# A change to a kernel

A Trainium2 kernel in raw Bass. Each change is traced through the code before it is run; then its result is given, and at the end why.

## The inputs

From the reference program:

~~~python
D_MODEL = 2048
BATCH = 1
SEQ = 256
DEPTH = 1
POOL_WIDTH = D_MODEL // 2
POOL_WINDOWS = (2, 4, 8, 16)
N_POOL_GROUPS = len(POOL_WINDOWS)
POOL_GROUP = POOL_WIDTH // N_POOL_GROUPS
N_Q_HEADS = 16
N_KV_HEADS = 4
GROUP = N_Q_HEADS // N_KV_HEADS
HEAD_DIM = D_MODEL // N_Q_HEADS
NSA_WIDTH = N_Q_HEADS * HEAD_DIM
KV_WIDTH = N_KV_HEADS * HEAD_DIM
CMP_BLOCK = 32
CMP_STRIDE = 16
CMP_HIDDEN = 2 * HEAD_DIM
SEL_BLOCK = 64
N_SEL = 16
WINDOW = 512
Q_BLOCK = 128
ROPE_THETA = 10000.0
EPS = 1e-6
NEG = -1e30
FORCE = 1e6
N_BRANCHES = 2
IN_SPLITS = (POOL_WIDTH, POOL_WIDTH, NSA_WIDTH, KV_WIDTH, KV_WIDTH, KV_WIDTH, KV_WIDTH,
             KV_WIDTH, KV_WIDTH, NSA_WIDTH, 3 * N_Q_HEADS)
D_IN = sum(IN_SPLITS)
HEAD_DIM_2 = 128
N_HEADS_A = D_MODEL // 256
N_KV_A = max(1, N_HEADS_A // 4)
N_HEADS_B = D_MODEL // 256
GRID_W = 64
NA_ROWS = 8
NA_COLS = 16
ROPE_AXIS_DIM = HEAD_DIM_2 // 2
D_FF = -(-(8 * D_MODEL) // (3 * 256)) * 256
NORM_EPS = 1e-6
def setup_inputs(seed=0):
    out = dict(first_inputs(seed))
    for name, value in second_inputs(seed + 1).items():
        if name != "x":
            out[name + "_2"] = value
    return out
def setup_inputs(seed=0):
    import zlib
    import numpy as np
    out = dict(_drawn_inputs(seed))
    spreads = {}
    factors = {'cmp_pe_k': 8.0,
     'cmp_w1_k': 3.286,
     'cmp_w2_k': 3.148,
     'cmp_pe_v': 7.384,
     'b_merge': 8.0,
     'b_ada_2': 3.214,
     'norm1_w_2': 8.0,
     'q_norm_w_2': 8.0,
     'k_norm_w_2': 8.0,
     'nat_rpb_2': 8.0,
     'norm2_w_2': 3.652}
    for name, (base, spread) in spreads.items():
        noise = np.random.default_rng([zlib.crc32(name.encode()), seed]).standard_normal(out[name].shape)
        drawn = base * np.exp(spread * noise) if base else spread * noise
        out[name] = __import__('jax').numpy.asarray(drawn.astype(out[name].dtype))
    for name, factor in factors.items():
        out[name] = (out[name] * factor).astype(out[name].dtype)
    return out
~~~

## The kernel

This version passes the check below. Parts that the changes do not touch are left out, as marked.

~~~python
from contextlib import ExitStack, contextmanager
import numpy as np
import concourse.bass as bass
from concourse import mybir
ALU = mybir.AluOpType
ACT = mybir.ActivationFunctionType
AX = mybir.AxisListType
F32 = mybir.dt.float32
F32R = mybir.dt.float32r
P = 128
S = 256
TB = S // P
D = 2048
KT = D // P
NC = 512
# ... lines 16 to 27 left out
NQ, NKV = 16, 4
# ... lines 29 to 32 left out
GRID_W, NA_ROWS, NA_COLS = 64, 8, 16
# ... lines 34 to 40 left out
T_K = D // 256
T_H = T_K // 2
T_Q = T_K // 4
PHASES = [
    ("kcvc", 2 * T_K), ("ks", T_K), ("kw", T_K), ("vs", T_K), ("cmp_k", 8), ("vw", T_K), ("cmp_v", 8), ("gbr", 1),
    ("q01", 2 * T_K), ("qup", 6 * T_K), ("nsa", 4 * 3 * T_K),
    ("merge1", 4 * (T_H + T_K)), ("out1", 4 * T_K),
    ("proj2", C_IN2 * T_K), ("gates2", 8 * T_K), ("merge2", 4 * 2 * T_H), ("out2", 4 * T_K),
    ("ff_first", 2 * T_K), ("ff", (FC - 1) * (2 * T_K + 4 * T_Q)), ("ff_last", 4 * T_Q),
]
T0, N_TILES = {}, 0
for _name, _n in PHASES:
    T0[_name] = N_TILES
    N_TILES += _n
CHUNKS = [
    ("kcvc", 2), ("ks", 1), ("kw", 1), ("vs", 1), ("cmp_k", 1), ("vw", 1), ("cmp_v", 1), ("gbr", 1),
    ("q01", 2), ("qup", 6), ("nsa", 12), ("merge1", 8),
    ("out1", 4), ("proj2", C_IN2), ("gates2", 8), ("merge2", 8), ("out2", 4),
    ("ff_first", 2), ("ff", 6 * (FC - 1)), ("ff_last", 4),
# ... lines 60 to 64 left out
ADA_TURN = {"proj": (12, 7), "nsa": (6, 4), "merge1": (18, 2), "proj2": (12, 4)}
# ... lines 66 to 88 left out
        self.sem, self.n, self.local = sem, 0, 0
# ... lines 90 to 101 left out
def build(nc, t):
    ctx = ExitStack()
    with ctx:
        K = 1024
# ... lines 106 to 113 left out
        def sem(name):
            return ctx.enter_context(nc.semaphore(name))
# ... lines 116 to 167 left out
        R = ADA + 20 * K
# ... lines 169 to 176 left out
        x1 = at("x1", R + 40 * K, [P, 4, TB, NC])
        fin1_b = at("fin1_b", R + 32 * K, [P, 4, NC])
        scale1_b = at("scale1_b", R + 16 * K, [P, 4, NC])
        shift1_b = at("shift1_b", R + 24 * K, [P, 4, NC])
        scale2_b = at("scale2_b", R + 8 * K, [P, 4, NC])
        shift2_b = at("shift2_b", R + 16 * K, [P, 4, NC])
        xw = at("xw", R + 56 * K, [P, 4, TB, NC])
        ya_hi = at("ya_hi", R, [P, 2, 4, S], F32R)
        yb_hi = at("yb_hi", R + 12 * K, [P, 2, 4, S], F32R)
        ya_lo = at("ya_lo", R + 56 * K, [P, 2, 4, S], F32R)
        yb_lo = at("yb_lo", R + 64 * K, [P, 2, 4, S], F32R)
        f_hi = at("f_hi", R, [P, 4, S], F32R)
        f_lo = at("f_lo", R + 4 * K, [P, 4, S], F32R)
        acc = at("acc", R + 8 * K, [P, 4, TB, NC])
        f2_hi = at("f2_hi", R + 56 * K, [P, 4, S], F32R)
        f2_lo = at("f2_lo", R + 60 * K, [P, 4, S], F32R)
        f_silu = at("f_silu", R + 24 * K, [P, TB, NC])
        f_act = at("f_act", R + 28 * K, [P, TB, NC])
        final_b = at("final_b", R + 32 * K, [P, 4, NC])
        xn = at("xn", SC, [P, 4, TB, NC])
        squares = at("squares", SC + 16 * K, [P, 2, NC])
        x0 = at("x0", R, [P, 4, TB, NC])
        ckT = at("ckT", SC, [P, 2, NKV, S])
        kbf = at("kbf", SC + 8 * K, [P, CMP_BLOCK, CMP_ROWS])
        kb_hi = at("kb_hi", SC + 16 * K, [P, CMP_BLOCK, CMP_ROWS], F32R)
        kb_lo = at("kb_lo", R, [P, CMP_BLOCK, CMP_ROWS], F32R)
        w2 = at("w2", SC + 8 * K, [P, 2, 2, HD])
        gbT = at("gbT", SC, [3 * NQ, S])
        kcr = at("kcr", SC + 10 * K, [N_CMP, NKV, HD])
        kct = at("kct", SC + 12 * K, [N_CMP, 4, NKV, HALF])
        hdn = at("hdn", SC + 24 * K, [CMP_ROWS, CMP_H])
        hdnT = at("hdnT", SC + 25 * K, [P, 2, 2, CMP_ROWS])
        prob = at("prob", SC, [P, 2, 4, S])
        rt = at("rt", SC, [P, 4, 4, HALF])
        kr1 = at("kr1", SC + 4 * K, [P, TB, 2, HD])
        pt = at("pt", SC + 8 * K, [P, 2, NC])
        qT = at("qT", SC + 12 * K, [P, 4, S])
        gT = at("gT", SC + 16 * K, [P, 4, S])
        qr = at("qr", SC + 20 * K, [P, TB, 4, HD])
        pcT = at("pcT", SC + 20 * K, [N_CMP, 2 * P])
        ot = at("ot", SC + 21 * K, [P, 2 * P])
        vg = at("vg", SC + 24 * K, [P, TB, 2, HD])
        vcg = at("vcg", SC + 26 * K, [N_CMP, HD])
        kT1 = at("kT1", R, [P, 2, S])
        gst1 = at("gst1", R + 2 * K, [P, TB, NC])
        vc = at("vc", R + 6 * K, [N_CMP, NKV, HD])
        band = at("band", R + 8 * K, [P, 4, TB, S])
        mix = at("mix", R + 16 * K, [P, 4, 2, POOL_G])
        poT = at("poT", SC, [P, 8, S])
        ya = at("ya", SC, [P, 4, TB, NC])
        ga = at("ga", SC + 16 * K, [P, TB, NC])
        gb = at("gb", SC + 20 * K, [P, TB, NC])
        ps = ctx.enter_context(nc.psum_tensor("ps", [P, 8, NC], F32))
        def pair(g):
            k = g.slot(2)
            return ps[:, 2 * k:2 * k + 2, :]
        raw_landed = [sem(f"raw_landed{k}") for k in range(RING)]
        hi_done, lo_done, tile_used = sem("hi_done"), sem("lo_done"), sem("tile_used")
        acc_free = sem("acc_free")
        half_done, half_free = sem("half_done"), sem("half_free")
        t_done, t_free = sem("t_done"), sem("t_free")
        ada_landed = [sem(f"ada_landed{k}") for k in range(ADA_RING)]
        ada_used, mod_kept = sem("ada_used"), sem("mod_kept")
        first_in = sem("first_in")
        x_in = [sem(f"x_in{c}") for c in range(4)]
        consts_in, c_in, c_ready = sem("consts_in"), sem("c_in"), sem("c_ready")
        norm_sq, norm_var, norm_std, rstd_ready = sem("norm_sq"), sem("norm_var"), sem("norm_std"), sem("rstd_ready")
        t_hi = sem("t_hi")
        proj_in = sem("proj_in")
        dve_chain, act_chain = sem("dve_chain"), sem("act_chain")
        ck_ready, kb_sum, kb_hi_done, kb_ready = sem("ck_ready"), sem("kb_sum"), sem("kb_hi_done"), sem("kb_ready")
        hdn_ready, hdnT_done, hdnT_ready, w2_in = sem("hdn_ready"), sem("hdnT_done"), sem("hdnT_ready"), sem("w2_in")
        cmp_done, kc_roped, kcT_done, cmp_ready = sem("cmp_done"), sem("kc_roped"), sem("kcT_done"), sem("cmp_ready")
        gbr_turned = sem("gbr_turned")
        band_in, po_done, po_copied, z_done = sem("band_in"), sem("po_done"), sem("po_copied"), sem("z_done")
        y_pool_ready = sem("y_pool_ready")
        scale_in, x1_in, fin_in = sem("scale_in"), sem("x1_in"), sem("fin_in")
        gate_sum, gates_out, gates_back = sem("gate_sum"), sem("gates_out"), sem("gates_back")
# ... lines 255 to 261 stand in the diff
        out_ready, out_done = sem("out_ready"), sem("out_done")
        hss_ready, hstd = sem("hss_ready"), sem("hstd")
        bias_in, bias_used = sem("bias_in"), sem("bias_used")
        class Attention:
            def __init__(self, kind, groups, branches, t_groups):
                self.kind, self.groups, self.br, self.tg = kind, groups, branches, t_groups
                self.q_ready = sem(kind + "_q_ready")
                self.v_ready = sem(kind + "_v_ready")
                self.aux_done = sem(kind + "_aux_done")
                self.aux_free = sem(kind + "_aux_free")
                self.qk_done = sem(kind + "_qk_done")
                self.max_ready = sem(kind + "_max_ready")
                self.exp_done = sem(kind + "_exp_done")
                self.p_ready = sem(kind + "_p_ready")
                self.pv_done = sem(kind + "_pv_done")
                self.o_ready = sem(kind + "_o_ready")
                self.y_hi_done = sem(kind + "_y_hi_done")
                self.y_done = sem(kind + "_y_done")
                self.nh = 4 // branches
                self.units = [(tb, h0) for tb in range(TB) for h0 in range(0, 4, self.nh)]
            def keys(self, tb):
                return P * (tb + 1) if self.kind == "nsa" else S
            def rounds(self, tb):
                if self.kind != "nsa":
                    return [[(0, sb)] for sb in range(TB)]
                return [[(b, 0) for b in range(2)]] if tb == 0 else [[(b, sb) for sb in range(TB)] for b in range(2)]
        nsa = Attention("nsa", NKV, 2, 2 + 2 + 2 * 2 + 2 * 3)
        gqa = Attention("gqa", 2, 1, 2 + 4)
        na = Attention("na", 2, 1, 2 + 2 + 4)
        nsa.fill = (8, 1, 3, 4, 3, 2, 3)
        gqa.fill = (6, 2, 3, 3, 2)
        na.fill = (2, 2, 4, 4, 4)
        nsa.chunks, gqa.chunks, na.chunks = 3, 2, 2
        HALF0 = {"nsa": 0, "gqa": 3 * nsa.groups, "na": 3 * nsa.groups + 2 * gqa.groups}
        TG, n = {}, 0
        for name, k in (("norm1", 8), ("nsa", nsa.tg * nsa.groups), ("pool", 4), ("merged1", 8),
                        ("norm2", 8), ("gqa", gqa.tg * 2), ("na", na.tg * 2), ("merged2", 8),
                        ("norm3", 8), ("ff", 2 * FC)):
            TG[name] = n
            n += k
        TH, n = {}, 0
        for name, k in (("norm1", 8), ("pool", 4), ("merged1", 8), ("norm2", 8), ("merged2", 8), ("norm3", 8),
                        ("ff", 2 * FC)):
            TH[name] = n
            n += k
        ROUNDS = [(0, 0), (1, 0), (0, 1), (1, 1), (2, 0), (2, 1), (3, 0), (3, 1)]
        SUM0, SQ0 = {"norm2": 0, "norm3": 5, "tail": 10}, {"norm2": 0, "norm3": 16, "tail": 24}
        BLOCK0, VAR0, XN0 = {"norm2": 0, "norm3": 1, "tail": 2}, {"norm2": 0, "norm3": 2, "tail": 4}, {"norm2": 0, "norm3": 8}
        MERGED = [(c, tb) for c in range(4) for tb in range(TB)]
        CMP_COL = NC - 2 * HD // 8
        CH_NSA = 80
        def score(k, w):
            return ps[:, 2 + k // 2, (k % 2) * S:(k % 2) * S + w]
        class Fill:
            def __init__(self, k, step, chunk):
                self.k, self.step, self.chunk, self.at = k, step, chunk, 0
            def __call__(self, n):
                for _ in range(n):
                    if self.at % T_K == T_K - 1:
                        self.chunk(self.at // T_K)
                    self.step(self.k + self.at)
                    self.at += 1
        block = ctx.enter_context(nc.Block())
        @block.sync
        def _(sp):
            ws = t["ws"]
            x_chunks = t["x"].rearrange("(b p) (c n) -> c p b n", b=TB, c=4)
            for k in range(RING):
                sp.dma_start(x0[:, k], x_chunks[k]).then_inc(x_in[k], 16)
                sp.dma_start(raw[:, k, :], ws[k]).then_inc(raw_landed[k], 16)
            laps = N_TILES // RING
            with sp.Fori(1, laps) as i:
                for k in range(RING):
                    sp.wait_ge(lo_done, RING * i + (k + 1 - RING))
                    sp.dma_start(raw[:, k, :], ws[RING * i + k]).then_inc(raw_landed[k], 16)
            for tile in range(laps * RING, N_TILES):
                sp.wait_ge(lo_done, tile + 1 - RING)
                sp.dma_start(raw[:, tile % RING, :], ws[tile]).then_inc(raw_landed[tile % RING], 16)
            for tb in range(TB):
                for c in range(4):
                    sp.wait_ge(out_ready, 4 * tb + c + 1)
                    sp.dma_start(t["out"][tb * P:(tb + 1) * P, c * NC:(c + 1) * NC], xn[:, c, tb, :])\
                        .then_inc(out_done, 16)
            sp.wait_ge(out_done, 16 * 4 * TB)
        @block.gpsimd
        def _(pool):
            for dst, name in ((ident, "ident"), (n1T, "n1T")):
                pool.dma_start(dst[:], t[name]).then_inc(first_in, 16)
            for c in range(4):
                pool.wait_ge(x_in[c], 16)
            small = [(trig1, "trig1"), (trigc, "trigc"), (causal, "causal"),
                     (cmask, "cmask"), (cvalid, "cvalid"), (n1T_2, "n1T_2"), (n2T_2, "n2T_2"),
                     (peT, "peT"), (b_adaT, "b_adaT")]
            for dst, name in small:
                pool.dma_start(dst[:], t[name]).then_inc(consts_in, 16)
            assert len(small) == N_CONSTS
            pool.dma_start(cb[:], t["c"].partition_broadcast(P)).then_inc(c_in, 16)
            pool.dma_start(bias_c[:], t["b_merge"][0].partition_broadcast(P)).then_inc(bias_c_in, 16)
            wa = t["wa"]
            def load_ada(k):
                pool.wait_ge(ada_used, (k + (1 - ADA_RING)).n)
                pool.dma_start(ada[:, k.slot(ADA_RING), :], wa[k.n]).then_inc(ada_landed[k.slot(ADA_RING)], 16)
            for k in range(ADA_RING):
                pool.dma_start(ada[:, k, :], wa[k]).then_inc(ada_landed[k], 16)
            early = 3 * ADA_TURN["proj"][0] // ADA_RING + 1
            with pool.Fori(1, early) as i:
                for k in range(ADA_RING):
                    load_ada(At(k, ADA_RING, i))
            pool.wait_ge(kb_ready, 2)
            pool.dma_start(w2[:], t["w2"]).then_inc(w2_in, 16)
            with pool.Fori(early, ADA0["nsa"] // ADA_RING + 1) as i:
                for k in range(ADA_RING):
                    load_ada(At(k, ADA_RING, i))
            def rows_store(n, a, b):
                pool.wait_ge(rows_ready, n)
                pool.dma_start(t["rows"][a:b].rearrange("a (k p) -> (a k) p", p=P), rowsT[0:(b - a) * KT, :])\
                    .then_inc(rows_out, 16)
            def row(n):
                return t["rows"][n].rearrange("(c n) -> c n", c=4).partition_broadcast(P)
            n = ADA_TURN["nsa"][0]
            def nsa_loads(i, at_i):
                for k in range(n):
                    load_ada(at_i(ADA0["nsa"] + ADA_RING + k))
                for c in range(2):
                    pool.wait_ge(gate_sum, 2 * i + c + 1)
                    pool.dma_start(bias_c[:], t["b_merge"][2 * i + c + 1].partition_broadcast(P)).then_inc(bias_c_in, 16)
            with pool.Fori(0, nsa.groups - 1) as i:
                nsa_loads(i, lambda k: At(k, n, i))
            pool.wait_ge(nsa.q_ready, nsa.groups)
            pool.dma_start(band[:], t["band"]).then_inc(band_in, 16)
            pool.wait_ge(nsa.v_ready, nsa.groups)
            pool.dma_start(mix[:], t["mix"]).then_inc(band_in, 16)
            nsa_loads(nsa.groups - 1, lambda k: At(k + n * (nsa.groups - 1)))
            pool.wait_ge(nsa.y_done, len(nsa.units) * nsa.groups + 1)
            pool.dma_start(scale_b[:], t["pool_scale"].partition_broadcast(P)).then_inc(scale_in, 16)
            def gates_load(b, c, used):
                pool.wait_ge(gate_used, used)
                for w, dst in enumerate((ga, gb)):
                    pool.dma_start(dst[:], t["gates"][b, 2 * c + w]).then_inc(gates_back, 16)
            pool.wait_ge(gates_out, 16 * 9)
            n = ADA_TURN["merge1"][0] // 2
            for c in range(4):
                gates_load(0, c, c + 1)
                if c == 0:
                    pool.wait_ge(bias_c_in, 16 * 9)
                    pool.dma_start(trig2[:], t["trig2"]).then_inc(trig2_in, 16)
                    pool.dma_start(qkn[:], t["qkn"].partition_broadcast(P)).then_inc(trig2_in, 16)
                for k in range(n):
# ... lines 410 to 424 stand in the diff
            pool.wait_ge(mod_ready, 2)
            for g in range(2):
                for tb in range(TB):
                    u = TB * g + tb
                    if u:
                        pool.wait_ge(bias_used, u)
                    for half in range(2):
                        tr = 2 * tb + half
                        for h in range(4):
                            pool.dma_start(
                                na_bias[64 * half:64 * half + 64, h, :],
                                t["rpb"][4 * g + h, :, (ROWS - 1 - tr) * GRID_W:(2 * ROWS - 1 - tr) * GRID_W])\
                                .then_inc(bias_in, 16)
                    if u == 1:
                        pool.wait_ge(gates_out, 16 * 11)
                        pool.wait_ge(gqa.y_done, len(gqa.units) * gqa.groups + 1)
                        gates_load(1, 0, 5)
            pool.wait_ge(gates_out, 16 * 17)
            for c in range(1, 4):
                gates_load(1, c, 4 + c + 1)
            rows_store(2, 2, 6)
            pool.wait_ge(rows_out, 32)
            pool.wait_ge(na.y_done, TB * na.groups + 1)
# ... lines 448 to 455 stand in the diff
            chain = Count(act_chain)
            def link(ins):
                chain.on(ins)
                act.wait_ge(act_chain, chain.n)
            def split(k):
                act.wait_ge(raw_landed[k.slot(RING)], k.lap(RING, 16))
                if not (k.i is None and k.base < RING):
                    act.wait_ge(tile_used, (k + (1 - RING)).n)
                act.activation(w_hi[:, k.slot(RING), :], raw[:, k.slot(RING), :], ACT.Copy).then_inc(hi_done, 1)
            def steps(k, n, last=N_TILES):
                for j in range(n):
                    if (k + j).i is not None or (k + j).base + RING < last:
                        split(k + (j + RING))
            def t_copy(r, dst, src=None):
                act.wait_ge(t_done, (r + 1).n)
                act.activation(dst, ps[:, 4 + r.slot(2), :] if src is None else src, ACT.Copy).then_inc(t_free, 1)
            squared = [0]
            def square(c, tb, weighted=False):
                n = squared[0]
                if n >= 2:
                    act.wait_ge(sq_done, n - 1)
                squared[0] += 1
                act.activation(squares[:, n % 2], (xw if weighted else x1)[:, c, tb, :], ACT.Square,
                               accum_out=sums[:, tb, int(weighted), c:c + 1]).then_inc(sq_done, 1)
            def chunk_squares(name, c):
                act.wait_ge(x_sum, SUM0[name] + c + 1)
                for tb in range(TB):
                    square(c, tb)
                if name == "norm2":
                    act.wait_ge(xw_ready, c + 1)
                    for tb in range(TB):
                        square(c, tb, True)
            def last_squares(name, tb):
                act.wait_ge(x_sum, SUM0[name] + 3 + tb + 1)
                square(3, tb)
                if name == "norm2":
                    act.wait_ge(xw_ready, 3 + tb + 1)
                    square(3, tb, True)
            def std(name, tb):
                act.wait_ge(var_ready, VAR0[name] + tb + 1)
                v = inv_rms[:, tb, 0:2 if name == "norm2" else 1]
                act.activation(v, v, ACT.Sqrt).then_inc(std_ready, 1)
            def across(name, kp):
                def round_hi(q):
                    c, tb = ROUNDS[q]
                    r = TG[name] + q
                    act.wait_ge(t_done, r + 1)
                    act.activation(a_hi[:, 4 * c:4 * c + 4, tb * P:(tb + 1) * P],
                                   ps[:, 4 + r % 2, :].rearrange("p (k s) -> p k s", k=4), ACT.Copy).then_inc(t_hi, 1)
                last_squares(name, 0)
                split(At(kp))
                std(name, 0)
                split(At(kp + 1))
                round_hi(0)
                split(At(kp + 2))
                split(At(kp + 3))
                round_hi(1)
                last_squares(name, 1)
                std(name, 1)
                round_hi(2)
                round_hi(3)
                split(At(kp + 4))
                split(At(kp + 5))
                round_hi(4)
                split(At(kp + 6))
                round_hi(5)
                split(At(kp + 7))
                round_hi(6)
                round_hi(7)
                for k in range(kp + 8, kp + 12):
                    split(At(k))
            def attention(a, i, g, tg, k, gc):
                nu = len(a.units)
# ... lines 529 to 533 left out
                def from_halves(dst, c, f):
                    s = [rstd[:, tb:tb + 1] if nsa_ else 1.0 for tb in range(TB)]
                    act.wait_ge(half_done, (hc + c + 1).n)
                    act.activation(dst[:, 0], ps[:, 0, :], f, scale=s[0]).then_inc(half_free, 1)
                    act.wait_ge(tile_used, (k + (c + 1) * T_K).n)
                    act.activation(dst[:, 1], ps[:, 1, :], f, scale=s[1]).then_inc(acc_free, 1)
# ... lines 540 to 589 left out
                for j in range(nu + 1):
                    if j < nu:
                        w = a.keys(a.units[j][0])
                        act.wait_ge(a.max_ready, (u0 + j + 1).n)
                        for row in range(4):
                            e = act.activation(prob[:, j % 2, row, 0:w], score(row, w), ACT.Exp,
                                               bias=nms[:, row:row + 1], scale=1.0 if na_ else SCALE,
                                               accum_out=den[:, row:row + 1])
# ... lines 598 to 611 left out
                    if j:
# ... lines 613 to 621 left out
                        else:
                            act.wait_ge(a.pv_done, (u0 + j + 1).n)
                            dst = yb_hi if na_ else ya_hi
                            act.activation(dst[:, i, :, tb * P:(tb + 1) * P],
# ... lines 626 to 660 left out
            def hidden(n):
                name = ("cmp_k", "cmp_v")[n]
                steps(At(T0[name]), 8)
                act.wait_ge(tile_used, T0[name] + 8)
# ... lines 665 to 683 left out
            act.wait_ge(tile_used, T0["cmp_k"] + 8)
# ... lines 685 to 689 left out
            act.wait_ge(tile_used, T0["gbr"] + 1)
# ... lines 691 to 713 left out
            def rows_copy(n, rows):
                act.wait_ge(rows_turned, n)
                if n > 1:
                    act.wait_ge(rows_out, 16 * (n - 1))
# ... lines 718 to 727 left out
            k = T0["merge1"]
# ... lines 729 to 741 left out
            steps(At(k + T_K), T_H)
            for c in range(1, 4):
                k = T0["merge1"] + c * (T_K + T_H)
# ... lines 745 to 748 left out
                steps(At(k + 6), T_K + T_H - 6)
# ... lines 750 to 763 left out
            out_chunks("out1", "norm2", "proj2", "merged1")
# ... lines 765 to 772 left out
            for c in range(4):
                k = T0["merge2"] + c * 2 * T_H
                if c == 0:
                    steps(At(k), 2 * T_H)
# ... lines 777 to 782 left out
            out_chunks("out2", "norm3", "ff_first", "merged2")
            def act_hi(j, dst):
                for r in range(2):
                    tr = At(TG["ff"] + r + 2 * j.base, 2 * j.per, j.i)
                    act.wait_ge(t_done, (tr + 1).n)
                    act.activation(dst[:, 2 * r:2 * r + 2, :], ps[:, 4 + tr.slot(2), :], ACT.Copy).then_inc(t_hi, 1)
# ... lines 789 to 799 left out
            gate_silu(At(G0["ff_first"]), At(0))
            steps(At(T0["ff_first"] + T_K), T_K)
# ... lines 802 to 821 left out
        def _(dve):
# ... lines 823 to 850 left out
            def rope(src, dst, tmp, trig, bcast):
# ... lines 852 to 855 left out
                chain.on(dve.tensor_tensor(dst[0], tmp[0], tmp[1], ALU.subtract))
                chain.on(dve.tensor_tensor(dst[1], tmp[2], tmp[3], ALU.add))
# ... lines 858 to 860 left out
            def attention(a, i, g, k, gc, ada0=None, kept=None):
# ... lines 862 to 866 left out
                def merge_gate(c):
                    if nsa_ and c:
# ... lines 869 to 874 left out
                        dve.wait_ge(tile_used, (k + (c + 1) * T_K).n)
# ... lines 876 to 883 left out
                else:
# ... lines 885 to 892 left out
                    def rope_k(src, dst):
                        rope((src[:, :, 0:HALF], src[:, :, HALF:HD]), (dst[:, :, 0:HALF], dst[:, :, HALF:HD]),
# ... lines 895 to 902 left out
                    else:
                        q = proj[:, i].rearrange("p t (h d) -> p t h d", h=4)
                        k_ = proj[:, 2, :, i * HD:(i + 1) * HD]
                        for w, (x, dst, n) in enumerate(((q, qr[:], 4), (k_.unsqueeze(2), kr2[:].unsqueeze(2), 1))):
                            s = hss[:, :, 4 * w:4 * w + n]
                            link(dve.tensor_tensor(dst, x, x, ALU.mult))
                            link(dve.tensor_reduce(s, dst, AX.X, ALU.add))
# ... lines 910 to 912 left out
                            link(dve.tensor_tensor(dst, x, s.unsqueeze(3).to_broadcast([P, TB, n, HD]), ALU.mult))
                            link(dve.tensor_tensor(dst, dst, qkn[:, w].unsqueeze(1).unsqueeze(1)
# ... lines 915 to 922 left out
                for j in range(nu + 1):
# ... lines 924 to 979 left out
                    if j:
# ... lines 981 to 983 left out
                        dst = {"nsa": (y_hi, y_lo), "gqa": (ya_hi, ya_lo), "na": (yb_hi, yb_lo)}[a.kind]
                        hi, lo = (d[:, i, h0:h0 + a.nh, tb * P:(tb + 1) * P] for d in dst)
# ... lines 986 to 1029 left out
            def block_sum(n, half):
                src = ckT[:, n].rearrange("p h (m l) -> p h m l", l=CMP_STRIDE)[:, :, half:half + N_CMP, :]
                ls = slice(half * CMP_STRIDE, (half + 1) * CMP_STRIDE)
                dst = kbf[:, ls, :].rearrange("p l (h m) -> p h m l", h=NKV)
                for h in range(NKV):
                    chain.on(dve.tensor_tensor(dst[:, h], src[:, h],
# ... lines 1036 to 1082 left out
            def both(row):
                return row.unsqueeze(1).to_broadcast([P, TB, NC])
# ... lines 1085 to 1099 left out
            def gate_part(blk, c, k, n, g, gate):
                dve.wait_ge(gates_back, 32 * c + 32 * (4 * blk + 1))
                dve.wait_ge(tile_used, k + n)
# ... lines 1103 to 1108 left out
            n = ADA_TURN["merge1"][0] // 2
            for c in range(4):
                k, g = T0["merge1"] + c * (T_K + T_H), G0["merge1"] + 2 * c
                a0, m0 = At(ADA0["merge1"] + n * c), n * (c % 2)
# ... lines 1113 to 1139 left out
                steps(At(k + T_K), T_H, a0 + 6, 3, m0 + 6)
                gate_part(0, c, k, T_K + T_H, g + 1, ga)
                merged_sum(c, g)
                if c % 2:
                    keep_modulation(At(ADA0["merge1"] + n * (c - 1)), 2 * n, At(KEPT0["merge1"] + c // 2))
            dve.wait_ge(x1_in, 32)
# ... lines 1146 to 1163 left out
            def across(name, kc, g, kp, add, spread, spare=lambda n: None):
                shift, which = (shift1_b, 1) if name == "norm2" else (shift2_b, 0)
                def normed(q):
                    c, tb = ROUNDS[q]
                    x = xn[:, c, tb, :]
                    dve.scalar_tensor_tensor(out=x, in0=x, scalar=inv_rms[:, tb, which:which + 1], in1=shift[:, c],
                                             op0=ALU.mult, op1=ALU.add).then_inc(xn_ready, 1)
                def round_lo(q):
                    c, tb = ROUNDS[q]
                    r = TG[name] + q
                    cols = slice(tb * P, (tb + 1) * P)
                    dve.wait_ge(t_hi, TH[name] + q + 1)
                    dve.tensor_tensor(a_lo[:, 4 * c:4 * c + 4, cols], ps[:, 4 + r % 2, :].rearrange("p (k s) -> p k s", k=4),
                                      a_hi[:, 4 * c:4 * c + 4, cols].bitcast(F32), ALU.subtract).then_inc(t_free, 1)
                dve.wait_ge(block_done, BLOCK0[name] + 1)
                add(0)
                variance(name, 0)
                inverse(name, 0)
                normed(0)
                split(At(kp))
                normed(1)
                split(At(kp + 1))
                round_lo(0)
                split(At(kp + 2))
                dve.wait_ge(tile_used, kc + T_K)
                add(1)
                round_lo(1)
                split(At(kp + 3))
                variance(name, 1)
                inverse(name, 1)
                normed(2)
                normed(3)
                spread(3)
                normed(4)
                round_lo(2)
                round_lo(3)
                split(At(kp + 4))
                normed(5)
                split(At(kp + 5))
                normed(6)
                normed(7)
                round_lo(4)
                split(At(kp + 6))
                round_lo(5)
                split(At(kp + 7))
                round_lo(6)
                round_lo(7)
                for n in range(4):
                    split(At(kp + 8 + n))
                    spare(n)
            def weigh(c):
                x = xn[:, c]
                link(dve.tensor_tensor(x, xw[:, c], both(scale1_b[:, c]), ALU.mult))
            def out1_sum(c, tb, g):
                w = slice(0, TB) if tb is None else slice(tb, tb + 1)
                x = x1[:, c, w]
                ins = dve.tensor_tensor(x, pair(g)[:, w], x, ALU.add)
                if tb != 0:
                    ins.then_inc(acc_free, 1)
                    dve.wait_ge(acc_free, g.n + 3)
                else:
                    link(ins)
                dve.sem_inc(x_sum, 1)
                link(dve.tensor_tensor(xw[:, c, w], x, fin1_b[:, c].unsqueeze(1).to_broadcast([P, w.stop - w.start, NC]),
                                       ALU.mult))
                dve.sem_inc(xw_ready, 1)
            for c in range(4):
                k = T0["out1"] + c * T_K
                g = At(G0["out1"] + c)
                if c == 0:
                    steps(At(k), 3)
                    merged_lo("merged1", 6)
                    steps(At(k + 3), 1)
                    merged_lo("merged1", 7)
# ... lines 1238 to 1244 stand in the diff
                    dve.wait_ge(tile_used, k + T_K)
                    if c == 0:
                        dve.wait_ge(fin_in, 16)
                    out1_sum(c, None, g)
            def residual(n):
                if n < TB:
                    dve.tensor_scalar(x1[:, :, n, :], xw[:, :, n, :], inv_rms[:, n, 0:1], None, ALU.mult)
            across("norm2", k, g, T0["proj2"], lambda tb: out1_sum(3, tb, g), weigh, residual)
            def copy_out(c, k, g):
                dve.wait_ge(tile_used, (k + T_K).n)
                dve.tensor_copy(proj[:, c], pair(g)).then_inc(acc_free, 1)
            copy_out(0, At(T0["proj2"]), At(G0["proj2"]))
            n = ADA_TURN["proj2"][0]
            with dve.Fori(0, C_IN2 // 2) as i:
                for c in range(2):
                    k = At(T0["proj2"] + (c + 1) * T_K, 2 * T_K, i)
                    steps(k, T_K, At(ADA0["proj2"] + c * n // 2, n, i), n // 2, c * n // 2)
                    copy_out(2 * i + (c + 1), k, At(G0["proj2"] + (c + 1), 2, i))
                keep_modulation(At(ADA0["proj2"], n, i), n, At(KEPT0["proj2"], 1, i))
            dve.wait_ge(acc_free, G0["gates2"] + 2)
            dve.sem_inc(proj_in, 1)
            dve.wait_ge(trig2_in, 32)
            for n, a in enumerate((gqa, gqa, na, na)):
                attention(a, n % 2, At(n % 2), At(T0["gates2"] + 2 * T_K * n), At(G0["gates2"] + 2 * n))
                if n == 0:
                    modulation_sums(2 * KT, N_ADA)
                    part = mod[:, 4 * KT:5 * KT]
                    link(dve.scalar_tensor_tensor(out=part, in0=part, scalar=1.0, in1=n2T_2[:], op0=ALU.add, op1=ALU.mult))
                    dve.sem_inc(mod_ready, 1)
            for c in range(4):
                k, g = T0["merge2"] + c * 2 * T_H, G0["merge2"] + 2 * c
                if c == 0:
                    steps(At(k), T_H)
                else:
                    steps(At(k), 3)
                    merged_lo("merged2", 2 * c - 2)
                    steps(At(k + 3), 1)
                gate_part(1, c, k, T_H, g, ga)
                steps(At(k + T_H), 1)
                if c:
                    merged_lo("merged2", 2 * c - 1)
                steps(At(k + T_H + 1), T_H - 1)
                gate_part(1, c, k, 2 * T_H, g + 1, gb)
                merged_sum(c, g)
            dve.wait_ge(g_in, 32)
            def out2_sum(c, tb, g):
                w = slice(0, TB) if tb is None else slice(tb, tb + 1)
                n = w.stop - w.start
                x, scaled = x1[:, c, w], gb[:, w]
                ins = dve.tensor_tensor(scaled, pair(g)[:, w], g12[:, 0, c, :].unsqueeze(1).to_broadcast([P, n, NC]), ALU.mult)
                if tb != 0:
                    ins.then_inc(acc_free, 1)
                    dve.wait_ge(acc_free, g.n + 3)
                else:
                    link(ins)
                link(dve.tensor_tensor(x, x, scaled, ALU.add))
                dve.sem_inc(x_sum, 1)
            def spread2(c):
                link(dve.tensor_tensor(xn[:, c], x1[:, c], both(scale2_b[:, c]), ALU.mult))
            for c in range(4):
                k = T0["out2"] + c * T_K
                g = At(G0["out2"] + c)
                if c == 0:
                    steps(At(k), 3)
                    merged_lo("merged2", 6)
                    steps(At(k + 3), 1)
                    merged_lo("merged2", 7)
# ... lines 1312 to 1318 stand in the diff
                    dve.wait_ge(tile_used, k + T_K)
                    out2_sum(c, None, g)
            def clear(n):
                chain.on(dve.memset(acc[:, n], 0.0))
            across("norm3", k, g, T0["ff_first"], lambda tb: out2_sum(3, tb, g), spread2, clear)
            dve.wait_ge(dve_chain, chain.n)
            per = 2 * T_K + 4 * T_Q
            def act_lo(j, hi, lo):
                for r in range(2):
                    tr = At(TG["ff"] + r + 2 * j.base, 2 * j.per, j.i)
                    h = At(TH["ff"] + r + 2 * j.base, 2 * j.per, j.i)
                    dve.wait_ge(t_hi, (h + 1).n)
                    dve.tensor_tensor(lo[:, 2 * r:2 * r + 2, :], ps[:, 4 + tr.slot(2), :],
                                      hi[:, 2 * r:2 * r + 2, :].bitcast(F32), ALU.subtract).then_inc(t_free, 1)
            def gated(k, g):
                dve.wait_ge(acc_free, (g + 3).n)
                dve.wait_ge(tile_used, (k + 2 * T_K).n)
                dve.tensor_tensor(f_act[:], pair(g + 1), f_silu[:], ALU.mult).then_inc(acc_free, 1)
                dve.wait_ge(acc_free, (g + 4).n)
                dve.sem_inc(act_ready, 1)
            def ff_chunk(k, g, j):
                steps(k, 2)
                act_lo(j + -1, f_hi, f_lo)
                steps(k + 2, 2 * T_K - 2)
                gated(k, g)
            def down(k, g, c0, c1):
                for c in range(c0, c1):
                    steps(k + c * T_Q, T_Q)
                    dve.wait_ge(tile_used, (k + (c + 1) * T_Q).n)
                    dve.tensor_tensor(acc[:, c], pair(g + c), acc[:, c], ALU.add).then_inc(acc_free, 1)
            k = At(T0["ff_first"])
            steps(k + T_K, T_K)
            gated(k, At(G0["ff_first"]))
            with dve.Fori(1, FC - 1) as j:
                k, g = At(T0["ff"] - per, per, j), At(G0["ff"] - 6, 6, j)
                ff_chunk(k, g, At(0, 1, j))
                down(k + 2 * T_K, g + 2, 0, 4)
            k, g = At(T0["ff"] + (FC - 2) * per), At(G0["ff"] + (FC - 2) * 6)
            ff_chunk(k, g, At(FC - 1))
            down(k + 2 * T_K, g + 2, 0, 2)
            act_lo(At(FC - 1), f2_hi, f2_lo)
            down(k + 2 * T_K, g + 2, 2, 4)
            dve.wait_ge(fin_in, 32)
            k, g = T0["ff_last"], G0["ff_last"]
            def g2(c, n=TB):
                return g12[:, 1, c, :].unsqueeze(1).to_broadcast([P, n, NC])
            def early_sum(c, part):
                if part == 0:
                    link(dve.tensor_tensor(acc[:, c], acc[:, c], g2(c), ALU.mult))
                else:
                    link(dve.tensor_tensor(x1[:, c], x1[:, c], acc[:, c], ALU.add))
            def hand_back(c):
                dve.wait_ge(tile_used, k + (c + 1) * T_Q)
                dve.tensor_tensor(acc[:, c], pair(At(g + c)), acc[:, c], ALU.add).then_inc(acc_free, 1)
            dve.wait_ge(acc_free, g + 2)
            early_sum(2, 0)
            early_sum(2, 1)
            steps(At(k), 1)
            early_sum(3, 0)
            steps(At(k + 1), 1)
            hand_back(0)
            early_sum(3, 1)
            steps(At(k + 2), 2)
            hand_back(1)
            for c in range(2):
                dve.wait_ge(acc_free, g + c + 3)
                early_sum(c, 0)
                early_sum(c, 1)
                dve.sem_inc(x_sum, 1)
            def last_sums(tb):
                for c in range(2, 4):
                    if tb:
                        dve.wait_ge(tile_used, k + (c + 1) * T_Q)
# ... lines 1392 to 1394 left out
                    link(dve.tensor_tensor(x1[:, c, tb], x1[:, c, tb], acc[:, c, tb], ALU.add))
                    dve.sem_inc(x_sum, 1)
            def finish(tb, c):
                dve.scalar_tensor_tensor(out=xn[:, c, tb, :], in0=x1[:, c, tb, :], scalar=inv_rms[:, tb, 0:1],
# ... lines 1399 to 1412 left out
        def _(pe):
            def tile(k, out, n, of, hi, lo, kts=2, rows=P, blocks=TB, width=NC):
# ... lines 1415 to 1424 left out
                mm.then_inc(tile_used, 1)
# ... lines 1426 to 1454 left out
            def across(name, kc, gc, ko):
# ... lines 1456 to 1468 left out
                for j in range(RING, T_K):
                    half_tile(kc + j, pair(gc), j, T_K, ah, al, 1).then_inc(tile_used, 1)
# ... lines 1471 to 1480 left out
                for j in range(RING):
                    if j % 2 == 0:
                        round_in(2 + j // 2)
                    half_tile(ko + j, pair(go), j, T_K, ah, al, 1).then_inc(tile_used, 1)
# ... lines 1485 to 1494 left out
            def attention(a, i, g, tg, k, gc):
# ... lines 1496 to 1501 left out
                def gate_tile(x):
# ... lines 1503 to 1505 left out
                    for tb in range(TB):
# ... lines 1507 to 1519 left out
                        if tb == 1:
                            mm.then_inc(tile_used, 1)
# ... lines 1522 to 1671 left out
            mm.then_inc(tile_used, 1)
# ... lines 1673 to 1717 left out
            k, g = At(T0["merge1"]), At(G0["merge1"])
# ... lines 1719 to 1758 left out
            gemm(k + T_K, g + 1, part(yp_hi), part(yp_lo), T_H)
            for c in range(1, 4):
                k, g = At(T0["merge1"] + c * (T_K + T_H)), At(G0["merge1"] + 2 * c)
# ... lines 1762 to 1766 left out
                gemm(k + T_K, g + 1, part(yp_hi), part(yp_lo), T_H)
            out_first("merged1", 0, T0["out1"], G0["out1"])
            for c in range(1, 3):
                gemm(At(T0["out1"] + c * T_K), At(G0["out1"] + c), ah, al, T_K)
            across("norm2", At(T0["out1"] + 3 * T_K), At(G0["out1"] + 3), At(T0["proj2"]))
# ... lines 1772 to 1784 left out
            for c in range(4):
                k, g = At(T0["merge2"] + c * 2 * T_H), At(G0["merge2"] + 2 * c)
                pe.wait_ge(acc_free, (g + 1).n)
                for j in range(T_H):
                    tile(k + j, pair(g), j, T_H, part4(ya_hi), part4(ya_lo))
# ... lines 1790 to 1792 left out
                for j in range(T_H):
                    tile(k + T_H + j, pair(g + 1), j, T_H, part4(yb_hi), part4(yb_lo))
                    if c and j == 0:
                        merged_turn("merged2", 1, 2 * c - 1)
            out_first("merged2", 1, T0["out2"], G0["out2"])
            for c in range(1, 3):
                gemm(At(T0["out2"] + c * T_K), At(G0["out2"] + c), ah, al, T_K)
            across("norm3", At(T0["out2"] + 3 * T_K), At(G0["out2"] + 3), At(T0["ff_first"]))
# ... lines 1801 to 1821 left out
            gemm(At(T0["ff_first"] + T_K), At(G0["ff_first"] + 1), ah, al, T_K)
# ... lines 1823 to 1834 left out
            for tb in range(TB):
                for c in range(2, 4):
                    if tb == 0:
                        pe.wait_ge(acc_free, (g + (c + 1)).n)
                    for j in range(T_Q):
                        mm = half_tile(k + (c * T_Q + j), pair(g + c), j, T_Q, part(f2_hi), part(f2_lo), tb)
                        if tb:
                            mm.then_inc(tile_used, 1)
# ... lines 1843 to 1849 left out
def constants():
# ... lines 1851 to 1857 left out
    row, col = (pos // GRID_W).astype(f), (pos % GRID_W).astype(f)
    ang2 = np.concatenate([row[:, None] * inv2[None], col[:, None] * inv2[None]], axis=-1)
# ... lines 1860 to 1940 left out
~~~

## The check

Each version is built for the chip and then run in the instruction-level simulator with its race detector on. The run must end, and the outputs must be finite and agree with the reference within bounds. A version can fail by a data race, a semaphore race, a deadlock, NaN or inf, wrong values, a read of memory that it has not written, or a refusal by the build. The simulator fills memory that was never written with NaN and refuses most reads of bytes that still belong to an earlier tile. The race detector takes semaphore waits and drains, with what follows from them, as order. Queue order serves between TensorE's matmuls and transposes, except in the row-tile case below; on another engine it does not order a compute instruction's write after an earlier compute instruction's read, whatever the distance. It also counts as data races, when nothing orders them, two engines on one PSUM bank and 32-partition quadrant, reads included; two matmuls from different row tiles of one tiling mode into one bank and quadrant; and two Pool instructions in which different Q7 cores both read or both write the same 16 partitions, the cores being counted from each operand's start partition. A wait on an engine's compute instruction covers its earlier compute instructions. Most reads of SBUF or PSUM bytes last written under another tensor's name are refused, padding included.

## Change 1, to the kernel above

~~~diff
--- before.py
+++ after.py
@@ -255,7 +255,7 @@
         bias_c_in, gate_used, trig2_in = sem("bias_c_in"), sem("gate_used"), sem("trig2_in")
         merged_ready = sem("merged_ready")
         mod_ready, rows_turned, rows_ready = sem("mod_ready"), sem("rows_turned"), sem("rows_ready")
-        rows_out, rows_in, g_in = sem("rows_out"), sem("rows_in"), sem("g_in")
+        rows_out, scale_rows, shift_rows, g_in = sem("rows_out"), sem("scale_rows"), sem("shift_rows"), sem("g_in")
         block_done, x_sum, xw_ready, sq_done = sem("block_done"), sem("x_sum"), sem("xw_ready"), sem("sq_done")
         var_ready, std_ready, xn_ready = sem("var_ready"), sem("std_ready"), sem("xn_ready")
         act_ready = sem("act_ready")
@@ -410,15 +410,17 @@
                     load_ada(At(ADA0["merge1"] + ADA_RING + n * c + k))
                 if c == 0:
                     rows_store(1, 0, 2)
-            pool.wait_ge(tile_used, T0["merge1"] + T_K + T_H)
-            for tb in range(TB):
-                pool.dma_start(x1[:, :, tb, :], t["x"][tb * P:(tb + 1) * P, :].rearrange("p (c n) -> p c n", c=4))\
-                    .then_inc(x1_in, 16)
+                    pool.wait_ge(tile_used, T0["merge1"] + T_K + T_H)
+                    for tb in range(TB):
+                        pool.dma_start(x1[:, :, tb, :], t["x"][tb * P:(tb + 1) * P, :].rearrange("p (c n) -> p c n", c=4))\
+                            .then_inc(x1_in, 16)
+                if c == 1:
+                    pool.wait_ge(rows_out, 16)
+                    pool.dma_start(scale1_b[:], row(1)).then_inc(scale_rows, 16)
             pool.wait_ge(tile_used, T0["out1"])
             pool.dma_start(fin1_b[:], t["final_norm_w"].partition_broadcast(P)).then_inc(fin_in, 16)
-            pool.wait_ge(rows_out, 16)
-            for dst, n in ((scale1_b, 1), (shift1_b, 0)):
-                pool.dma_start(dst[:], row(n)).then_inc(rows_in, 16)
+            pool.wait_ge(tile_used, T0["out1"] + T_K)
+            pool.dma_start(shift1_b[:], row(0)).then_inc(shift_rows, 16)
             with pool.Fori((ADA0["proj2"] + ADA_RING) // ADA_RING, 2 * N_ADA // ADA_RING) as i:
                 for k in range(ADA_RING):
                     load_ada(At(k, ADA_RING, i))
@@ -448,8 +450,10 @@
             for n, part in enumerate((2, 5)):
                 pool.dma_start(g12[:, n], row(part)).then_inc(g_in, 16)
             pool.wait_ge(tile_used, T0["out2"])
-            for dst, n in ((scale2_b, 4), (shift2_b, 3)):
-                pool.dma_start(dst[:], row(n)).then_inc(rows_in, 16)
+            pool.dma_start(scale2_b[:], row(4)).then_inc(scale_rows, 16)
+            pool.wait_ge(tile_used, T0["out2"] + T_K)
+            pool.dma_start(shift2_b[:], row(3)).then_inc(shift_rows, 16)
+            pool.wait_ge(tile_used, T0["ff_first"] + 2 * T_K)
             pool.dma_start(final_b[:], t["final_w"].partition_broadcast(P)).then_inc(fin_in, 16)
         @block.scalar
         def _(act):
@@ -1238,7 +1242,9 @@
                 else:
                     steps(At(k), RING)
                     if c == 1:
-                        dve.wait_ge(rows_in, 32)
+                        dve.wait_ge(scale_rows, 16)
+                    if c == 3:
+                        dve.wait_ge(shift_rows, 16)
                     weigh(c - 1)
                 if c < 3:
                     steps(At(k + RING), T_K - RING)
@@ -1312,7 +1318,9 @@
                 else:
                     steps(At(k), RING)
                     if c == 1:
-                        dve.wait_ge(rows_in, 64)
+                        dve.wait_ge(scale_rows, 32)
+                    if c == 3:
+                        dve.wait_ge(shift_rows, 32)
                     spread2(c - 1)
                 if c < 3:
                     steps(At(k + RING), T_K - RING)
~~~

### Trace

1. Hunks in order.
 - Semaphores: `rows_in` becomes `scale_rows` and `shift_rows`, one semaphore more.
 - Pool, merge1: the wait on `T0["merge1"] + T_K + T_H` and the two `x1` loads (R+40K to R+56K) move from after the c loop into `c == 0`. The `scale1_b` load (R+16K to R+24K) moves to `c == 1`.
 - Pool, out1: `shift1_b` (R+24K to R+32K) is loaded after `T0["out1"] + T_K`.
 - Pool, tail: `scale2_b` (R+8K to R+16K) loads at `T0["out2"]`, `shift2_b` (R+16K to R+24K) at `T0["out2"] + T_K`, and `final_b` (R+32K to R+40K) after `T0["ff_first"] + 2 * T_K`.
 - DVE, out1 and out2: `rows_in` 32 and 64 become `scale_rows` 16 and 32 at c == 1, and `shift_rows` 16 and 32 at c == 3.

2. Counts. `scale_rows` gets +16 from `scale1_b` and +16 from `scale2_b`. DVE waits for 16, then 32. `shift_rows` likewise. Could one load's partial increments fill another's wait? The Trainium skill (DMA: Bandwidth & Descriptors) warns of that when two DMAs in flight share a semaphore. `scale2_b` starts only after tile_used reaches `T0["out2"]`, far behind the DVE's first wait at out1 c == 1, since all of proj2, gates2 and merge2 need the norm2 result. So each wait has one DMA in flight. Closed. The semaphores in the visible lists (about a dozen per attention times three, plus single names) stay below the 256 on the core, of which some are reserved.

3. `x1` moved to c == 0: does Pool wait for something that needs Pool's later work? T_K = 8, T_H = 4, so the wait is for 12 merge1 tiles. Before it Pool has issued `gates_load(0, 0, 1)`, trig2, qkn, n = 9 ada loads and `rows_store(1, 0, 2)`. The DVE's last visible ada use in c == 0 is `steps(At(k + T_K), T_H, a0 + 6, 3, m0 + 6)`, that is a0+6 to a0+8. The loads have reached ADA_RING + 8 past ADA0["merge1"]. The weights come from SP. Nothing for chunk 0 is owed by Pool after this point, so the 12 tiles can complete.

4. Is the chunk 1 gate load now too late? `gates_load(0, 1, 2)` stands behind the 12-tile wait. Chunk 1's `gate_part` needs `gates_back` of 64 and chunk 1's tiles, which come after the first 12. The `gate_used` increments are in lines left out, but ga serves `gate_part(0, c, k, T_K + T_H, g + 1, ga)`, which itself waits for tile 12 of chunk 0, so ga could not be released much earlier. Only time is at stake. Closed.

5. `x1` bytes. In the old text the wait's number was 12 tiles, but the loads stood behind `gates_load(0, 3, 4)`, so they really began after gate_used had reached 4. Now they begin once chunk 0's tiles are done. Who uses R+40K to R+56K in chunks 1 to 3? Of the printed names, `x1` alone covers that range; `fin1_b` ends at R+40K and `xw` starts at R+56K. Band and mix end at R+24K. Lines 116 to 176 hold the other addresses and are left out. Could the attention outputs that chunk 3 still reads lie there? With the old order the x1 load could start at the end of chunk 2, before PE had read them for chunk 3, which would be an unordered overwrite in a version that passes. So operands read in all four chunks are not there. What PE reads only up to tile 12 is covered by the wait. A buffer read by ACT or DVE alone only in chunks 1 and 2 cannot be excluded from the print, yet no printed line shows one.

6. `x1` consumers: `dve.wait_ge(x1_in, 32)` after the merge1 loop stays and the count is still 2 × 16. ACT's squares of x1 follow `x_sum`. `x_chunks` and this load both only read DRAM. Closed.

7. `scale1_b` at c == 1, bytes R+16K to R+24K. Printed tenant: `mix` (4 × 2 × 256 × 4 B = 8K), exactly this range. Also `yb_hi` at R+12K to R+20K, written only in the na phase, later. Is mix still read? Pool-branch results feed `gemm(k + T_K, g + 1, part(yp_hi), part(yp_lo), T_H)` of chunk 0, whose four tiles come after the mixing. Pool waited for tile 12 at c == 0, and a wait on PE's tile covers PE's earlier matmuls, as well as the engines that fed them. So mix's reads are over. `band` ends at R+16K. Could yp_hi or yp_lo lie in R+16K? The addresses are not printed, so this remains the weakest place of the change.

8. `scale1_b` source. `rows_store(1, 0, 2)` writes rows 0 and 1 to DRAM with +16 on `rows_out`; `pool.wait_ge(rows_out, 16)` precedes `row(1)`. The Trainium skill (DMA page) requires exactly this completion wait, since two DMAs on a queue are not ordered. For row(0) the same wait stands earlier in Pool's program. `rows_store(2, 2, 6)` touches other rows. `rows_ready` 1 was already awaited within c == 0 in the old order, so the new `rows_out` wait adds no new dependency.

9. `shift1_b` after out1's first chunk. Its first read is `normed(0)` in `across("norm2", ...)`, after the c loop reaches 3, where `shift_rows` 16 is awaited before `weigh(2)`. Does Pool's wait for `T0["out1"] + 8` need Pool? Out1 chunk 0 needs `fin1_b`, issued before this wait, and `scale_rows`, issued in merge1. No. The next ada loads begin at `ADA0["proj2"] + ADA_RING`; merge1's 4 × 9 loads already reach that point, and out1's steps carry no ada. No cycle.

10. `weigh(0)` at c == 1 reads `scale1_b` with `scale_rows` 16 awaited; `weigh(1)` and `weigh(2)` follow in DVE order. None reads `shift1_b`. `spread2` likewise reads only `scale2_b`, and `normed` for norm3 reads `shift2_b` after `shift_rows` 32.

11. `scale2_b` and `shift2_b` targets. R+8K to R+24K overlaps `yb_hi` (R+12K to R+20K), whose last reader is merge2's last tile. The first waits for `T0["out2"]`, the second for 8 more. `clear(n)` zeroes `acc` at R+8K to R+24K inside across norm3, after `normed(7)`, hence after both DMA waits. `scale2_b` reads are linked by `spread2`; the clears' order against the shift reads is unchanged.

12. `final_b` after `T0["ff_first"] + 16`. R+32K to R+40K was fin1_b; f_act ends at R+32K, so no overlap. ff_first's tiles and DVE's work before them need no `fin_in`. DVE waits for 32 only before the tail of ff. Pool has nothing later that others need. No hang.

13. Operands: all loads are plain DRAM-to-SBUF DMAs of the old shapes from the Pool queue, with no cast, and only their place changed.

14. Weighing. Counts, DRAM order and queue positions all close. The riskiest new access is the early `scale1_b` write over `mix`, together with the early `x1` write; both are closed as far as printed by `pool.wait_ge(tile_used, T0["merge1"] + T_K + T_H)`. The residual risk is a data race or an overwrite with a buffer whose address is left out. The forecast is a pass.

Verdict before the run: it passes the check (chance of passing: 77 in 100).

### Result

The version passed the check. It also gave the right result on a Trainium2 chip.

## Why change 1 passed

A near version failed with a semaphore race:

~~~text
SemaphoreRace: DVE (I-5057) waits for semaphore $165 rows_in >= 32, which can be met by Pool (I-615) (incremented it to 32) and also by Pool (I-617) (incremented it to 48): on hardware the wait may pass after either.
~~~

From that version to this one (the hunks that bear on the fault; one other is left out):

~~~diff
--- before.py
+++ after.py
@@ -256,5 +256,5 @@
         merged_ready = sem("merged_ready")
         mod_ready, rows_turned, rows_ready = sem("mod_ready"), sem("rows_turned"), sem("rows_ready")
-        rows_out, rows_in, scale1_in, g_in = sem("rows_out"), sem("rows_in"), sem("scale1_in"), sem("g_in")
+        rows_out, scale_rows, shift_rows, g_in = sem("rows_out"), sem("scale_rows"), sem("shift_rows"), sem("g_in")
         block_done, x_sum, xw_ready, sq_done = sem("block_done"), sem("x_sum"), sem("xw_ready"), sem("sq_done")
         var_ready, std_ready, xn_ready = sem("var_ready"), sem("std_ready"), sem("xn_ready")
@@ -417,9 +417,9 @@
                 if c == 1:
                     pool.wait_ge(rows_out, 16)
-                    pool.dma_start(scale1_b[:], row(1)).then_inc(scale1_in, 16)
+                    pool.dma_start(scale1_b[:], row(1)).then_inc(scale_rows, 16)
             pool.wait_ge(tile_used, T0["out1"])
             pool.dma_start(fin1_b[:], t["final_norm_w"].partition_broadcast(P)).then_inc(fin_in, 16)
             pool.wait_ge(tile_used, T0["out1"] + T_K)
-            pool.dma_start(shift1_b[:], row(0)).then_inc(rows_in, 16)
+            pool.dma_start(shift1_b[:], row(0)).then_inc(shift_rows, 16)
             with pool.Fori((ADA0["proj2"] + ADA_RING) // ADA_RING, 2 * N_ADA // ADA_RING) as i:
                 for k in range(ADA_RING):
@@ -451,7 +451,7 @@
                 pool.dma_start(g12[:, n], row(part)).then_inc(g_in, 16)
             pool.wait_ge(tile_used, T0["out2"])
-            pool.dma_start(scale2_b[:], row(4)).then_inc(rows_in, 16)
+            pool.dma_start(scale2_b[:], row(4)).then_inc(scale_rows, 16)
             pool.wait_ge(tile_used, T0["out2"] + T_K)
-            pool.dma_start(shift2_b[:], row(3)).then_inc(rows_in, 16)
+            pool.dma_start(shift2_b[:], row(3)).then_inc(shift_rows, 16)
             pool.wait_ge(tile_used, T0["ff_first"] + 2 * T_K)
             pool.dma_start(final_b[:], t["final_w"].partition_broadcast(P)).then_inc(fin_in, 16)
@@ -1319,7 +1319,7 @@
                     steps(At(k), RING)
                     if c == 1:
-                        dve.wait_ge(rows_in, 32)
+                        dve.wait_ge(scale_rows, 32)
                     if c == 3:
-                        dve.wait_ge(rows_in, 48)
+                        dve.wait_ge(shift_rows, 32)
                     spread2(c - 1)
                 if c < 3:
~~~

The easiest place to break is the DVE wait in out2 at `c == 1`. The near version put `shift1_b`, `scale2_b` and `shift2_b` on one semaphore, so `rows_in` went 16, 32, 48. Its wait `dve.wait_ge(rows_in, 32)` meant only `scale2_b`. Pool issues `shift2_b` after `pool.wait_ge(tile_used, T0["out2"] + T_K)`. That needs chunk 0's eight tiles, not the DVE's wait, which comes later, after `steps(At(k), RING)` of chunk 1. Both loads can therefore be in flight. The message says so: I-615 raises to 32, I-617 to 48, likely `scale2_b` and `shift2_b`.

The passing version uses `.then_inc(scale_rows, 16)` for row 4 and `.then_inc(shift_rows, 16)` for row 3, so `dve.wait_ge(scale_rows, 32)` can be met by `scale2_b` alone. Within each semaphore the second load is held by a tile count of out2, which cannot come before the DVE has passed its out1 waits. The rule comes from the message; the DMA page gives the hardware reason, two in-flight DMAs sharing a semaphore. The kernel before the change was safe because `rows_in` 32 and 64 each awaited both loads of a pair.

The trace in hindsight. The forecast was right. Step 2 decided it: one load in flight per semaphore, with the second gated by out2. It argued this for `scale_rows` and gave `shift_rows` only "likewise", yet step 14 ranked address overlaps higher.

Step 5 is false: "the x1 load could start at the end of chunk 2". Nine `load_ada` calls of c == 3 stood before it, the last waiting for `ada_used` of ADA0["merge1"] + 36, chunk 3's final slice (`a0 + 6`, 3 more). So its inference about operands read in all four chunks does not follow.

Step 9 also errs in saying that out1 chunk 0 needs `fin1_b` and `scale_rows`. The DVE waits for `fin_in` only after `dve.wait_ge(tile_used, k + T_K)` of chunk 0, and for `scale_rows` only at `c == 1`, so the tiles that Pool awaits need neither. Its conclusion that there is no cycle holds all the more.

Steps 5 and 7 rested on left-out addresses and pool-branch lines. The pass settles for the simulator, and the chip result supports, that neither the early `x1` nor the early `scale1_b` load hits live data.

To carry over. When a pair of DMA loads awaited together is split into separate waits at different times, check for each wait whether a later load on the same semaphore is ordered neither after that wait nor after the increments that the wait counts; if so, give the two loads separate semaphores.
